# A change to a kernel

A Trainium2 kernel in raw Bass. Each change is traced through the code before it is run; then its result is given, and at the end why.

## The inputs

From the reference program:

~~~python
D_MODEL = 1024
BATCH = 1
SEQ = 512
DEPTH = 1
DEC_BATCH = 8
DEC_SEQ = 8
PAST_LEN = 4096
PAGE_SIZE = 128
GLA_HEADS = 4
GLA_DK = (D_MODEL // 2) // GLA_HEADS
GLA_DV = D_MODEL // GLA_HEADS
GLA_GATE_RANK = 16
GLA_TAU = 16.0
HGRN_EXPAND = 128
HGRN_HEADS = D_MODEL // HGRN_EXPAND
HGRN_DV = D_MODEL // HGRN_HEADS
LB_FLOOR = 1e-20
D_FF = ((8 * D_MODEL // 3 + 255) // 256) * 256
CHUNK = 64
EPS = 1e-6
SPLIT_SIZES = (
    GLA_HEADS * GLA_DK,
    GLA_HEADS * GLA_DK,
    GLA_HEADS * GLA_DV,
    GLA_HEADS * GLA_DV,
    GLA_GATE_RANK,
    HGRN_HEADS * HGRN_EXPAND,
    HGRN_HEADS * HGRN_EXPAND,
    HGRN_HEADS * HGRN_DV,
    HGRN_HEADS * HGRN_DV,
    D_MODEL,
    D_MODEL,
)
D_IN = sum(SPLIT_SIZES)
kernel_name = "gla_hgrn2_parallel_decoder_step"
_drawn_inputs = setup_inputs
def setup_inputs(seed: int = 0) -> dict:
    key = jax.random.key(seed)
    ks = jax.random.split(key, 16)
    f32 = jnp.float32
    nrm = lambda k, s, sc: jax.random.normal(k, s, f32) * sc
    gain = lambda k, s: 1.0 + 0.05 * jax.random.normal(k, s, f32)
    return {
        "x_prompt": nrm(ks[0], (BATCH, SEQ, D_MODEL), 1.0),
        "x_sample": nrm(ks[1], (DEC_BATCH, DEC_SEQ, D_MODEL), 1.0),
        "state_gla": nrm(ks[2], (DEPTH, DEC_BATCH, GLA_HEADS, GLA_DK, GLA_DV), 0.5),
        "state_hgrn": nrm(ks[3], (DEPTH, DEC_BATCH, HGRN_HEADS, HGRN_EXPAND, HGRN_DV), 0.5),
        "norm_mix_pre": gain(ks[4], (DEPTH, D_MODEL)),
        "norm_mix_post": gain(ks[5], (DEPTH, D_MODEL)),
        "norm_ffn_pre": gain(ks[6], (DEPTH, D_MODEL)),
        "norm_ffn_post": gain(ks[7], (DEPTH, D_MODEL)),
        "w_in": nrm(ks[8], (DEPTH, D_MODEL, D_IN), D_MODEL ** -0.5),
        "gla_w_lr2": nrm(ks[9], (DEPTH, GLA_GATE_RANK, GLA_HEADS * GLA_DK), GLA_GATE_RANK ** -0.5),
        "gla_b_lr": nrm(ks[10], (DEPTH, GLA_HEADS * GLA_DK), 0.1),
        "gla_onorm": gain(ks[11], (DEPTH, GLA_DV)),
        "hgrn_lb": nrm(ks[12], (DEPTH, HGRN_HEADS * HGRN_EXPAND), 0.5),
        "hgrn_onorm": gain(ks[13], (DEPTH, HGRN_DV)),
        "w_out": nrm(ks[14], (DEPTH, D_MODEL, D_MODEL), D_MODEL ** -0.5),
        "w_ffn_in": nrm(jax.random.fold_in(ks[15], 0), (DEPTH, D_MODEL, 2 * D_FF), D_MODEL ** -0.5),
        "w_ffn_out": nrm(jax.random.fold_in(ks[15], 1), (DEPTH, D_FF, D_MODEL), D_FF ** -0.5),
    }
def setup_inputs(seed=0):
    import zlib
    import numpy as np
    out = dict(_drawn_inputs(seed))
    spreads = {}
    factors = {}
    for name, (base, spread) in spreads.items():
        noise = np.random.default_rng([zlib.crc32(name.encode()), seed]).standard_normal(out[name].shape)
        drawn = base * np.exp(spread * noise) if base else spread * noise
        out[name] = __import__('jax').numpy.asarray(drawn.astype(out[name].dtype))
    for name, factor in factors.items():
        out[name] = (out[name] * factor).astype(out[name].dtype)
    return out
~~~

## The kernel

This version passes the check below. Parts that the changes do not touch are left out, as marked.

~~~python
from contextlib import ExitStack
import concourse.bass as bass
import concourse.mybir as mybir
ALU = mybir.AluOpType
ACT = mybir.ActivationFunctionType
F32 = mybir.dt.float32
F32R = mybir.dt.float32r
I32 = mybir.dt.int32
P = 128
D = 1024
KT = D // P
TP, NB, SL = 512, 8, 8
TS = NB * SL
T = TP + TS
HT = T // 2
C = 128
NC = TP // C
NT = NC + 1
GH, HH = 4, 8
GR, DVG = 16, 256
FF = 2816
FT = FF // P
EPS = 1e-6
TAU = 16.0
LEVELS = (1, 2, 4, 8, 16, 32, 64)
NL = len(LEVELS)
G = GH
ENDS = [0]
for _w in (512, 512, 1024, 1024, GR, 1024, 1024, 1024, 1024, 1024, 1024):
    ENDS.append(ENDS[-1] + _w)
GQ, GK, GV, GG, GLR, HQ, HF, HI, HG, GA, GB = ENDS[:-1]
UNITS = [(HF, 256, 0), (HF, 256, 1), (GK, 128, 0), (GQ, 128, 0), (HQ, 256, 0), (HQ, 256, 1),
         (GV, 256, 0), (GV, 256, 1), (HI, 256, 0), (HI, 256, 1),
         (GA, 256, 0), (GG, 256, 0), (GA, 256, 1), (GG, 256, 1),
         (GB, 256, 0), (HG, 256, 0), (GB, 256, 1), (HG, 256, 1)]
NU = len(UNITS)
GATE0 = 10
# ... lines 38 to 44 stand in the diff
         16: ["o0", "o1", "ss0", "o2"], 17: ["ss1", "o3", "ss2", "norm0", "norm1", "norm2", "ss3"]}
STEPS = [s for n in range(NU) for s in AFTER.get(n, [])]
NR = len(STEPS)
STEP = {name: r for r, name in enumerate(STEPS)}
assert NR % 2 == 0
def build(nc, x_prompt, x_sample, state_gla, state_hgrn, norm_mix_pre, norm_mix_post, norm_ffn_pre,
          norm_ffn_post, w_in, gla_w_lr2, gla_b_lr, gla_onorm, hgrn_lb, hgrn_onorm, w_out, w_ffn_in,
          w_ffn_out, y_prompt, y_sample, gla_prompt, gla_sample, hgrn_prompt, hgrn_sample):
    keep = ExitStack()
    def sb(name, shape, dt=F32, on=None):
        return (on or keep).enter_context(nc.sbuf_tensor(name, shape, dt))
    def sem(name):
        return keep.enter_context(nc.semaphore(name))
    x_hi = sb("x_hi", [P, KT, T], F32R)
    x_lo = sb("x_lo", [P, KT, T], F32R)
    w_raw_t = sb("w_raw_t", [P, NRAW, KT, P])
    w_hi_t = sb("w_hi_t", [P, NSPL, KT, P], F32R)
    w_lo_t = sb("w_lo_t", [P, NSPL, KT, P], F32R)
    ident = sb("ident", [P, P])
    eps_c = sb("eps_c", [P, 1])
    one_c = sb("one_c", [P, 1])
    gain = sb("gain", [P, 2, KT])
    stat = sb("stat", [P, 2, NT])
    h_t = sb("h_t", [P, NT, D])
    ps = keep.enter_context(nc.psum_tensor("ps", [P, 8, 512], F32))
    def proj(u):
        return ps[:, 2 * (u % 2):2 * (u % 2) + 2, 0:HT]
    def slot(r):
        return ps[:, 4 + 2 * (r % 2):6 + 2 * (r % 2), :].rearrange("p a b -> p (a b)")
    def halves(ap):
        return ap.rearrange("p (a b) -> p a b", a=2)
    w_raw = [sem(f"w_raw{i}") for i in range(NRAW)]
    w_hi = sem("w_hi")
    w_lo = sem("w_lo")
    unit_done = sem("unit_done")
    unit_free = sem("unit_free")
# ... lines 81 to 85 left out
    x_in = [sem(f"x_in{c}") for c in range(NT)]
# ... lines 87 to 111 left out
    o_sq = sem("o_sq")
    rst = sem("rst")
    merged_s = sem("merged_s")
    m_hi = sem("m_hi")
    v2 = lambda w: w.rearrange("o (k p) n -> p (o k) n", p=P)
    win_v, wout_v, wf1_v, wf2_v = v2(w_in), v2(w_out), v2(w_ffn_in), v2(w_ffn_out)
    xp_v = x_prompt.rearrange("o (c p) d -> c p (o d)", p=P)
    xs_v = x_sample.rearrange("b t d -> (b t) d")
    yp_v = y_prompt.rearrange("o (c p) d -> c p (o d)", p=P)
    ys_v = y_sample.rearrange("b t d -> (b t) d")
    tok = lambda c: P if c < NC else TS
    gla_v = lambda t: t.rearrange("o b h k v -> k (o b h) v").rearrange("k (b h) v -> k h b v", h=GH)
    hgrn_v = lambda t: t.rearrange("o b h k v -> k (o b h) v").rearrange("k (b h) v -> k h b v", h=HH)
    head = lambda t, i: t[:, bass.ds(i, 1), :, :].rearrange("k o b v -> k (o b) v")
    def held(eng, scratch, s, value):
        eng.wait_ge(s, value)
# ... lines 128 to 133 stand in the diff
        nc.scalar.activation(w_hi_t[:, u % NSPL, 0:nk, :], w_raw_t[:, u % NRAW, 0:nk, :],
                             ACT.Copy).then_inc(w_hi, 1)
    def split_lo(u, nk=KT):
        nc.vector.tensor_tensor(w_lo_t[:, u % NSPL, 0:nk, :], w_raw_t[:, u % NRAW, 0:nk, :],
                                w_hi_t[:, u % NSPL, 0:nk, :].bitcast(F32), ALU.subtract).then_inc(w_lo, 1)
    def unit_passes(u, out, hi, lo, nk=KT, first=True, last=True, ready=None):
        todo = [(w, x, k) for k in range(nk) for w, x in ((w_lo_t, hi), (w_hi_t, lo), (w_hi_t, hi))]
        for i, (w, x, k) in enumerate(todo):
            if ready is not None and i % 3 == 0:
                ready(k)
            for q in range(2):
                m = nc.tensor.matmul(out[:, q, :], w[:, u % NSPL, k, :], x(k, q),
                                     start=first and i == 0, stop=last and i == len(todo) - 1)
        return m
    xh = lambda k, q: x_hi[:, k, q * HT:(q + 1) * HT]
    xl = lambda k, q: x_lo[:, k, q * HT:(q + 1) * HT]
    merged_stack = ExitStack()
    merged = sb("merged", [P, KT, T], F32, merged_stack)
    sa = ExitStack()
    A = lambda name, shape, dt=F32: sb(name, shape, dt, sa)
    Z = A("Z", [P, 3, T])
    L4 = A("L4", [P, 4, T])
    T3 = A("T3", [P, 3, T])
    B = A("B", [P, 3, T])
    Q = A("Q", [P, 3, T])
    K = A("K", [P, 3, T])
    Am = A("Am", [P, NC * 3, C])
    As = A("As", [TS, 3, TS])
    v_t = A("v_t", [P, NT, 4 * P])
    k_t = A("k_t", [P, NT, 3 * P])
    sp_t = A("sp_t", [P, NC, 4 * P])
    ssg = h_t[:, 0:2, :].rearrange("p a (b v) -> p (a b) v", v=DVG)
    ssh = h_t[:, 2:4, :].rearrange("p a (b h v) -> p (a b) h v", h=2, v=P)
    Gt = A("Gt", [P, 4, T])
    E2 = A("E2", [P, 2, T])
    glr = A("glr", [GR, T])
# ... lines 170 to 175 left out
    rowm = A("rowm", [TS, NB])
# ... lines 177 to 181 left out
    dec = A("dec", [P, 3, NC + NB])
    k_flat = k_t[:, :, :].rearrange("p a b -> p (a b)")
    kblk = [t[:, :, :].rearrange("p a b -> p (a b)")[0:TS, 0:NB * P].rearrange("p (b d) -> p b d", b=NB)
            for t in (T3, B, T3)]
    over, at = {1: Z[:, :, :]}, 0
    for L in (2, 4, 8, 16, 32, 64, 128):
        blocks = (T if L <= SL else TP) // L
        over[L] = B[:, :, :].rearrange("p a b -> p (a b)")[:, at:at + 3 * blocks].rearrange("p (h n) -> p h n", h=3)
        at += 3 * blocks
    assert at <= 3 * T
    xt = [h_t[:, c, :] for c in range(NT)]
    square = v_t[:, :, :].rearrange("p a b -> p (a b)")[:, 0:D]
# ... lines 194 to 198 left out
    with block:
        @block.sync
        def _(sp):
            for c in range(NT):
                sp.dma_start(xt[c][0:tok(c), :], xp_v[c] if c < NC else xs_v).then_inc(x_in[c], 16)
# ... lines 204 to 207 left out
            with nc.sync.Fori(0, G) as j:
                j18 = sp.snap(j * NU)
                for n, (col, width, t) in enumerate(UNITS):
                    first = (j * (width // P) + (col // P + t)) * P + col % P
                    sp.wait_ge(w_lo, j18 + (n + 1))
                    load_unit(sp, n + 1, win_v[:, :, bass.ds(first, P)])
            for u in range(UB, UB + 2):
                sp.wait_ge(w_lo, u)
                load_unit(sp, u, wout_v[:, :, (u - UB) * P:(u - UB + 1) * P])
            sp.wait_ge(w_lo, UB + 2)
        @block.gpsimd
        def _(pool):
# ... lines 220 to 224 left out
            for t in (ident, ones, mask, rowm, pool_w):
                ins = nc.gpsimd.memset(t[:], 0.0 if t is ident else 1.0)
                ins.then_inc(consts, 1)
# ... lines 228 to 249 left out
            pool.wait_ge(turned, KT)
# ... lines 251 to 254 left out
            def store_states(j, heads=2):
                hold(sp_s, j * 2 + 2)
                pool.dma_start(gla_prompt.rearrange("o b h k v -> k (o b h) v")[:, bass.ds(j, 1), :],
                               sp_t[:, NC - 1:NC, 0:DVG]).then_inc(st_out, 16)
                pool.dma_start(hgrn_prompt.rearrange("o b h k v -> k (o b h) v")[:, bass.ds(2 * j, 2), :],
                               sp_t[:, NC - 1, DVG:2 * DVG].rearrange("k (h v) -> k h v", h=2)).then_inc(st_out, 16)
# ... lines 261 to 272 left out
        def _(act):
            scratch = act.alloc_register("act_scratch")
# ... lines 275 to 283 left out
            act.activation(stat[:, 1, :], stat[:, 1, :], ACT.Exp, scale=-0.5).then_inc(squared, 1)
            for u in range(2):
                act.wait_ge(w_raw[u % NRAW], loaded(u))
                split_hi(u)
            for k in range(KT):
# ... lines 289 to 291 left out
                act.activation(x_hi[:, k, :], turn_slot(ps, k)[:, 0:T], ACT.Copy, scale=gain[:, 0, k:k + 1]).then_inc(x_hi_s, 1)
            act.wait_ge(w_raw[2 % NRAW], loaded(2))
            split_hi(2)
            act.wait_ge(lb_d, 1)
            act.activation(lb[:, 1, :], lb[:, 1, :], ACT.Exp).then_inc(lb_a, 1)
            act.wait_ge(lb_d, 2)
            act.activation(lb[:, 5, :], lb[:, 5, :], ACT.Ln, scale=-1.0, bias=one_c[:, :]).then_inc(lb_a, 1)
            act.wait_ge(unit_done, 1)
            act.activation(halves(glr[:, :]), proj(0)[0:GR], ACT.Copy).then_inc(unit_free, 1)
            with nc.scalar.Fori(0, G) as j:
# ... lines 302 to 306 left out
                def freed(ins, name):
                    ins.then_inc(step_free[STEP[name] % 2], 1)
                def evacuate(n):
                    hold(unit_done, j18 + (n + 2))
                    src = proj(n + 1)
                    if n < 2:
                        if n == 0:
                            hold(merged_s, j + 1)
                        act.activation(halves(Z[:, 1 + n, :]), src, ACT.Copy).then_inc(unit_free, 1)
                    elif n == 2:
                        act.activation(halves(K[:, 0, :]), src, ACT.Copy).then_inc(unit_free, 1)
                    elif n < 6:
                        act.activation(halves(Q[:, n - 3, :]), src, ACT.Copy,
                                       scale=float(P) ** -0.5 if n == 3 else 1.0).then_inc(unit_free, 1)
                    elif n < GATE0:
                        act.activation(halves(Gt[:, n - 6, :]), src, ACT.Copy).then_inc(unit_free, 1)
                    elif n % 2 == 0:
                        hold(gate_s, j * 4 + ((n - GATE0) // 2 + 1))
                        act.activation(halves(E2[:, 0, :]), src, ACT.Sigmoid).then_inc(unit_free, 1)
                    else:
                        act.activation(halves(E2[:, 1, :]), src, ACT.Sigmoid)
                        act.activation(halves(Gt[:, (n - GATE0) // 2, :]), src, ACT.Copy).then_inc(unit_free, 1)
                def spread(h):
                    for b in range(NB):
                        ins = act.activation(kblk[h][:, b, :], k_t[0:TS, NC, h * P:(h + 1) * P], ACT.Copy, scale=rowm[:, b:b + 1])
                    ins.then_inc(kblk_s, 1)
# ... lines 333 to 337 left out
                def turn_v(d):
# ... lines 339 to 341 left out
                    ins = act.activation(v_t[0:TS, NC, d * P:(d + 1) * P], s[0:TS, TP:TP + P], ACT.Copy)
                    freed(ins, f"v{d}")
                act.preload_act_table_set("natural_log_exp_and_others")
                for n in range(NU):
# ... lines 346 to 352 left out
                    if n == 2:
# ... lines 354 to 362 left out
                        act.activation(T3[:, :, :], T3[:, :, :], ACT.Ln, bias=one_c[:, :]).then_inc(z_abs, 1)
# ... lines 364 to 398 left out
                for h in range(3):
                    step(f"norm{h}")
                    freed(act.activation(Z[:, h, :], slot(STEP[f"norm{h}"])[:, 0:T], ACT.Ln,
                                         scale=1.0 / (DVG if h == 0 else P), bias=eps_c[:, :]), f"norm{h}")
                    act.drain()
                    act.activation(Z[:, h, :], Z[:, h, :], ACT.Exp, scale=-0.5).then_inc(rst, 1)
            act.wait_ge(unit_done, UB)
            act.wait_ge(merged_s, G)
            for k in range(KT - 2):
                act.activation(x_hi[:, k, :], merged[:, k, :], ACT.Copy).then_inc(m_hi, 1)
        @block.vector
        def _(dve):
            dve.memset(eps_c[:, :], EPS)
            dve.memset(one_c[:, :], 1.0)
            dve.memset(stat[:, :, :], 1.0).then_inc(setup, 1)
            dve.drain().then_inc(w_lo, 1)
            dve.drain().then_inc(unit_free, 1)
# ... lines 416 to 420 left out
            for c in range(NT):
                dve.tensor_scalar(xt[c][0:tok(c), :], xt[c][0:tok(c), :], stat[0:tok(c), 1, c:c + 1], None, ALU.mult).then_inc(scaled, 1)
            dve.wait_ge(small, 16 * 6)
            for k in range(KT):
                dve.wait_ge(x_hi_s, k + 1)
                dve.scalar_tensor_tensor(x_lo[:, k, :], turn_slot(ps, k)[:, 0:T], gain[:, 0, k:k + 1],
                                         x_hi[:, k, :].bitcast(F32), ALU.mult, ALU.subtract).then_inc(x_lo_s, 1)
                if k in (KT - 4, KT - 1):
                    u = (KT - 4, KT - 1).index(k)
                    dve.wait_ge(w_hi, u + 1)
                    split_lo(u)
            dve.wait_ge(w_hi, 3)
            split_lo(2)
            dve.tensor_tensor(lb[:, 1, :], gain[:, 1, :], gain[:, 1, :], ALU.subtract).then_inc(lb_d, 1)
# ... lines 435 to 446 left out
            with nc.vector.Fori(0, G) as j:
# ... lines 448 to 451 left out
                def freed(ins, name):
                    ins.then_inc(step_free[STEP[name] % 2], 1)
# ... lines 454 to 457 left out
                def block_decays():
# ... lines 459 to 464 left out
                    dve.tensor_copy(dec[:, :, NC:NC + NB], over[SL][:, :, TP // SL:T // SL]).then_inc(dec_s, 1)
                def level_next(i):
# ... lines 467 to 469 left out
                    if 2 * L > SL:
# ... lines 471 to 474 left out
                        first, behind = two[:, :, :, 0:1], two[:, :, :, 1:2]
                    else:
# ... lines 477 to 479 left out
                        first, behind = two[:, :, 0:1], two[:, :, 1:2]
                    dve.tensor_tensor(qf, qf, first.broadcast_to(shape), ALU.mult)
                    ins = dve.tensor_tensor(kf, kf, behind.broadcast_to(shape), ALU.mult)
                    ins.then_inc(lvl if i < NL - 1 else qs, 1)
                def level_take(i):
# ... lines 485 to 491 left out
                    ins = dve.copy_predicated(
# ... lines 493 to 495 left out
                    if L <= 4:
                        n = TS // 2 // L
                        o = 3 * NC * C // 2
                        ins = dve.copy_predicated(
# ... lines 500 to 503 left out
                def diagonal(i):
                    step(f"diag{i}")
                    s = slot(STEP[f"diag{i}"])
                    if i < 2:
                        ins = dve.tensor_tensor(Am[:, 6 * i:6 * i + 6, :], s[:, 0:6 * C].rearrange("p (h t) -> p h t", t=C),
                                                ident[:, :].rearrange("p (o t) -> p o t", o=1).broadcast_to([P, 6, C]), ALU.mult)
                    else:
                        ins = dve.tensor_tensor(As[:, :, :], s[0:TS, 0:3 * TS].rearrange("p (h t) -> p h t", t=TS),
                                                ident[0:TS, 0:TS].rearrange("p (o t) -> p o t", o=1).broadcast_to([TS, 3, TS]), ALU.mult)
                    freed(ins, f"diag{i}")
                def gate(t):
# ... lines 515 to 517 left out
                    dve.scalar_tensor_tensor(Gt[:, t, :], Gt[:, t, :], onm[:, min(t, 2):min(t, 2) + 1], E2[:, 0, :],
                                             ALU.mult, ALU.mult).then_inc(gate_s, 1)
                dve.tensor_copy(wlr[:, :], wlr4[:, bass.ds(j * P, P)]).then_inc(lbj_s, 1)
                dve.tensor_copy(blr[:, :], blr4[:, bass.ds(j, 1)]).then_inc(lbj_s, 1)
                for a, b in ((0, 5), (1, 4)):
                    dve.tensor_copy(lbj[:, a, :], lb[:, b, bass.ds(2 * j, 2)]).then_inc(lbj_s, 1)
                dve.drain()
                for n in range(NU):
                    if 8 <= n < 8 + NL:
                        level_next(n - 8)
                    dve.wait_ge(w_hi, j18 + (n + 4))
                    split_lo(n + 3)
                    if n == 3:
# ... lines 531 to 533 left out
                        dve.tensor_tensor(K[:, 1:3, :], L4[:, 1:3, :], Z[:, 1:3, :], ALU.subtract).then_inc(l_dve, 1)
# ... lines 535 to 540 left out
                    if n == 7:
# ... lines 542 to 544 left out
                        dve.tensor_tensor(Q[:, :, :], Q[:, :, :], Z[:, :, :], ALU.mult).then_inc(lvl, 1)
# ... lines 546 to 551 left out
                    if n == 16:
                        dve.wait_ge(st_in, j * 48 + 48)
                        dve.memset(tick[:, :], 0.0)
                        for i in range(2):
# ... lines 556 to 558 left out
                            for c in (2 * i, 2 * i + 1):
                                dS = s[:, (c % 2) * 4 * P:(c % 2 + 1) * 4 * P]
                                if c == 0:
                                    ins = dve.tensor_copy(sp_t[:, 0, :], dS)
                                else:
                                    if c != 2:
                                        dve.drain()
                                    for h, (a, b) in enumerate(((0, 256), (256, 384), (384, 512))):
                                        ins = dve.scalar_tensor_tensor(sp_t[:, c, a:b], sp_t[:, c - 1, a:b], dec[:, h, c:c + 1],
# ... lines 568 to 570 left out
                def sample_states(i):
# ... lines 572 to 574 left out
                    for b in (range(4 * i, 4 * i + 4) if i < 2 else range(NB)):
                        st = ssg[:, b, :] if h == 0 else ssh[:, b, h - 1, :]
                        ins = dve.scalar_tensor_tensor(st, st, dec[:, h, NC + b:NC + b + 1],
# ... lines 578 to 593 left out
                dve.tensor_tensor(merged[:, bass.ds(2 * j, 2), :], L4[:, 0:2, :], L4[:, 2:4, :], ALU.add).then_inc(merged_s, 1)
                sample_states(3)
        @block.tensor
        def _(pe):
# ... lines 598 to 607 left out
            pe.wait_ge(w_lo, 2)
            pe.wait_ge(x_lo_s, KT - 3)
            unit_passes(0, proj(0), xh, xl, ready=lambda k: pe.wait_ge(x_lo_s, k + 1)).then_inc(unit_done, 1)
            with nc.tensor.Fori(0, G) as j:
# ... lines 612 to 615 left out
                def do_step(name):
# ... lines 617 to 666 left out
                    elif name[0] == "o":
                        d = int(name[1:])
                        h = head_of[d]
                        cols = slice(d * P, (d + 1) * P)
# ... lines 671 to 700 left out
                for n in range(NU):
                    pe.wait_ge(unit_free, j18 + (n + 1))
                    pe.wait_ge(w_lo, j18 + (n + 3))
                    unit_passes(n + 1, proj(n + 1), xh, xl).then_inc(unit_done, 1)
# ... lines 705 to 728 left out
    with nc.Block() as block:
        @block.sync
        def _(sp):
            sp.dma_start(head(hgrn_v(hgrn_sample), HH - 1), last_head).then_inc(st_last, 16)
            for u in range(UB + 2, UC + 2):
                sp.wait_ge(w_lo, u)
                src = wout_v[:, :, (u - UB) * P:(u - UB + 1) * P] if u < UC else wf1_v[:, :, (u - UC) * FF:(u - UC) * FF + P]
                load_unit(sp, u, src)
                if u == UB + 4:
                    sp.wait_ge(st_out, 80 * G - 16)
                    sp.wait_ge(st_last, 16)
                    for c in range(NT):
                        sp.dma_start(h_t[0:tok(c), c, :], xp_v[c] if c < NC else xs_v).then_inc(h_in, 16)
                    sp.dma_start(g_post[:, :], norm_mix_post.partition_broadcast(P).rearrange("p o d -> p (o d)")).then_inc(h_in, 16)
                    sp.dma_start(g_pre[:, :], norm_ffn_pre.partition_broadcast(P).rearrange("p o d -> p (o d)")).then_inc(h_in, 16)
        @block.scalar
        def _(act):
            for k in range(KT - 2, KT):
                act.activation(x_hi[:, k, :], merged[:, k, :], ACT.Copy).then_inc(m_hi, 1)
            for u in range(UB, UC):
                act.wait_ge(w_raw[(u + 2) % NRAW], loaded(u + 2))
                act.wait_ge(unit_done, u)
                split_hi(u + 2)
                act.wait_ge(unit_done, u + 1)
                act.activation(halves(mt[:, u - UB, :]), proj(u), ACT.Copy).then_inc(unit_free, 1)
            def rms(c, src, done):
                n = tok(c)
                act.activation(msq[0:n, :], src, ACT.Square, accum_out=stat[0:n, 0, c:c + 1])
                act.drain()
                act.activation(stat[0:n, 1, c:c + 1], stat[0:n, 0, c:c + 1], ACT.Ln, scale=1.0 / D, bias=eps_c[0:n, :])
                act.drain()
                act.activation(stat[0:n, 1, c:c + 1], stat[0:n, 1, c:c + 1], ACT.Exp, scale=-0.5).then_inc(done, 1)
            for i in range(NT + 2):
                if i < NT:
                    act.wait_ge(m_tok, i + 1)
                    rms(i, tok_slot(ps, i)[0:tok(i), :], m_rms)
                if 1 <= i <= NT:
                    act.wait_ge(h_s, i)
                    rms(i - 1, h_t[0:tok(i - 1), i - 1, :], h_rms)
                if i >= 2:
                    c = i - 2
                    act.wait_ge(h_turn, c + 1)
                    act.activation(x_hi[:, :, c * P:c * P + tok(c)], turned_tile(c), ACT.Copy).then_inc(f_hi, 1)
        @block.vector
        def _(dve):
            for k in range(KT):
                dve.wait_ge(m_hi, k + 1)
                dve.tensor_tensor(x_lo[:, k, :], merged[:, k, :], x_hi[:, k, :].bitcast(F32), ALU.subtract).then_inc(m_lo, 1)
            for u in range(UB, UC):
                dve.wait_ge(w_hi, u + 3)
                split_lo(u + 2)
            dve.wait_ge(h_in, 16 * (NT + 2))
            for i in range(NT + 2):
                if i < NT:
                    n, half = tok(i), hn[0:tok(i), i % 3, :]
# ... lines 784 to 786 left out
                    dve.scalar_tensor_tensor(half, tok_slot(ps, i)[0:n, :], stat[0:n, 1, i:i + 1], g_post[0:n, :],
                                             ALU.mult, ALU.mult).then_inc(m_half, 1)
                    dve.drain()
                    dve.tensor_tensor(h_t[0:n, i, :], h_t[0:n, i, :], half, ALU.add).then_inc(h_s, 1)
                if 1 <= i <= NT:
                    c = i - 1
                    n = tok(c)
                    dve.wait_ge(h_rms, c + 1)
                    dve.scalar_tensor_tensor(hn[0:n, c % 3, :], h_t[0:n, c, :], stat[0:n, 1, c:c + 1], g_pre[0:n, :],
                                             ALU.mult, ALU.mult).then_inc(hn_s, 1)
                if i >= 2:
                    c = i - 2
                    dve.wait_ge(f_hi, c + 1)
                    cols = slice(c * P, c * P + tok(c))
                    dve.tensor_tensor(x_lo[:, :, cols], turned_tile(c), x_hi[:, :, cols].bitcast(F32), ALU.subtract).then_inc(f_lo, 1)
        @block.tensor
        def _(pe):
            for u in range(UB, UC):
                pe.wait_ge(unit_free, u)
                pe.wait_ge(w_lo, u + 2)
                unit_passes(u, proj(u), xh, xl,
                            ready=(lambda k: pe.wait_ge(m_lo, k + 1)) if u == UB else None).then_inc(unit_done, 1)
            def turn_m(c):
                if c >= 4:
                    pe.wait_ge(f_lo, c - 3)
                for k in range(KT):
                    m = nc.tensor.transpose(tok_slot(ps, c)[0:tok(c), k * P:(k + 1) * P], mt[:, k, c * P:c * P + tok(c)], ident[:, :])
                m.then_inc(m_tok, 1)
            pe.wait_ge(unit_free, UC + 1)
            for c in range(4):
                turn_m(c)
            for c in range(NT):
                n = tok(c)
                if c == 2:
                    turn_m(4)
                pe.wait_ge(m_half, c + 1)
                pe.wait_ge(hn_s, c + 1)
                for k in range(KT):
                    m = nc.tensor.transpose(tok_slot(ps, c)[:, k * P:k * P + n], hn[0:n, c % 3, k * P:(k + 1) * P], ident[0:n, 0:n])
# ... lines 826 to 837 stand in the diff
    LOOPS = (FT - 1) // PAIRS
# ... lines 839 to 845 stand in the diff
                    first = sp.snap(i * (PAIRS * P) + ((n // 2 + 1) * P + n % 2 * FF))
                    sp.wait_ge(w_lo, i6 + (UC + 2 + n))
# ... lines 848 to 854 stand in the diff
            act.reg_mov(scratch, 0)
            def pair(i6, i3, p):
                for n in (2 * p, 2 * p + 1):
                    held(act, scratch, w_raw[(UC + n + 2) % NRAW], loaded(UC + n + 2, i3))
                    held(act, scratch, unit_done, i6 + (UC + n))
                    split_hi(UC + n + 2, KT)
                    held(act, scratch, unit_done, i6 + (UC + n + 1))
                    if n % 2 == 0:
                        held(act, scratch, ff_l, i3 + (p + 1))
                        act.activation(halves(fe[:, 0, :]), proj(UC + n), ACT.Sigmoid)
                        act.activation(halves(fa[:, 0, :]), proj(UC + n), ACT.Copy).then_inc(unit_free, 1)
                        act.drain().then_inc(ff_a, 1)
            with nc.scalar.Fori(0, LOOPS) as i:
                i6 = act.snap(i * 2 * PAIRS)
                i3 = act.snap(i * PAIRS)
                act.preload_act_table_set("sigmoid_and_others")
                for p in range(PAIRS):
                    pair(i6, i3, p)
            pair(2 * PAIRS * LOOPS, PAIRS * LOOPS, 0)
        @block.vector
        def _(dve):
            dve.memset(fe[:, :, 0:1], 0.0).then_inc(ff_l, 1)
            def pair(i6, i3, p, row):
                for n in (2 * p, 2 * p + 1):
                    dve.wait_ge(w_hi, i6 + (UC + n + 3))
                    split_lo(UC + n + 2)
                dve.wait_ge(ff_a, i3 + (p + 1))
                dve.tensor_tensor(fa[:, 0, :], fa[:, 0, :], fe[:, 0, :], ALU.mult)
                dve.drain()
                dve.wait_ge(unit_done, i6 + (UC + 2 * p + 2))
                dve.tensor_tensor(halves(fe[:, 0, :]), halves(fa[:, 0, :]), proj(UC + 2 * p + 1), ALU.mult).then_inc(unit_free, 1)
# ... lines 886 to 892 stand in the diff
                for p in range(PAIRS):
                    pair(i6, i3, p, bass.ds(i * PAIRS + p, 1))
            pair(2 * PAIRS * LOOPS, PAIRS * LOOPS, 0, slice(FT - 1, FT))
        @block.tensor
        def _(pe):
            def pair(i6, p):
                for n in (2 * p, 2 * p + 1):
                    pe.wait_ge(unit_free, i6 + (UC + n))
                    pe.wait_ge(w_lo, i6 + (UC + n + 2))
                    unit_passes(UC + n, proj(UC + n), xh, xl).then_inc(unit_done, 1)
            with nc.tensor.Fori(0, LOOPS) as i:
                i6 = pe.snap(i * 2 * PAIRS)
                for p in range(PAIRS):
# ... lines 906 to 1061 stand in the diff
def turn_slot(ps, k):
    return ps[:, 2 * (k % 4):2 * (k % 4) + 2, :].rearrange("p a b -> p (a b)")
def tok_slot(ps, c):
    return ps[:, 2 * (c % 4):2 * (c % 4) + 2, :].rearrange("p a b -> p (a b)")
_INS = ["x_prompt", "x_sample", "state_gla", "state_hgrn", "norm_mix_pre", "norm_mix_post", "norm_ffn_pre",
        "norm_ffn_post", "w_in", "gla_w_lr2", "gla_b_lr", "gla_onorm", "hgrn_lb", "hgrn_onorm", "w_out",
        "w_ffn_in", "w_ffn_out"]
_BY_FEATURE = ("norm_mix_pre", "gla_b_lr", "gla_onorm", "hgrn_lb", "hgrn_onorm")
_OUTS = [((1, 512, 1024), "float32"), ((8, 8, 1024), "float32"), ((1, 1, 4, 128, 256), "float32"),
         ((1, 8, 4, 128, 256), "float32"), ((1, 1, 8, 128, 128), "float32"), ((1, 8, 8, 128, 128), "float32")]
def kernel(**inputs):
    import numpy as _np
    import concourse.bacc as _bacc
    from concourse import mybir as _mybir
    from concourse.bass_utils import run_bass_kernel_spmd as _run
    nc = _bacc.Bacc("TRN2", target_bir_lowering=False, num_devices=1)
    arrays, args = {}, []
    for name in _INS:
        a = inputs[name]
        if name in _BY_FEATURE:
            a = _np.asarray(a).reshape(-1, 128).T
# ... lines 1083 to 1085 left out
    for i, (shape, dtype) in enumerate(_OUTS):
# ... lines 1087 to 1091 left out
~~~

## The check

Each version is built for the chip and then run in the instruction-level simulator with its race detector on. The run must end, and the outputs must be finite and agree with the reference within bounds. A version can fail by a data race, a semaphore race, a deadlock, NaN or inf, wrong values, a read of memory that it has not written, or a refusal by the build. The simulator fills memory that was never written with NaN and refuses most reads of bytes that still belong to an earlier tile.

## Change 1, to the kernel above

~~~diff
--- before.py
+++ after.py
@@ -38,7 +38,11 @@
 UB = 1 + G * NU
 UC = UB + D // P
 UD = UC + 2 * FT
-KCUT = ((0, 8), (8, 8), (16, 6))
+HALF = D // 2
+KPAIRS = FT // 2
+ND = 2 * KPAIRS
+ORDER = (NC, 0, 1, 2, 3)
+F_BANK = {(0, 4): 4, (0, 0): 5, (0, 1): 6, (0, 2): 7, (0, 3): 2, (1, 4): 3, (1, 0): 0, (1, 1): 1, (1, 2): 4, (1, 3): 5}
 NRAW, NSPL = 2, 3
 AFTER = {1: ["decay"], 6: ["diag0", "diag1", "diag2"], 7: ["level0", "v0"], 8: ["level1", "v1"], 9: ["level2", "v2"],
          10: ["level3", "v3"], 11: ["level4"], 12: ["level5"], 13: ["level6"], 14: ["kt0", "kt1"], 15: ["ds0", "ds1"],
@@ -128,6 +132,12 @@
         eng.reg_alu(scratch, scratch, 1, ALU.add)
     def load_unit(eng, u, src, nk=KT):
         eng.dma_start(w_raw_t[:, u % NRAW, 0:nk, :], src).then_inc(w_raw[u % NRAW], 16)
+    def rows(t):
+        return t.rearrange("p k n -> p (k n)").rearrange("p (a n) -> p a n", a=2)
+    def load_rows(eng, n):
+        u, (half, kp) = UD + n, divmod(n, KPAIRS)
+        eng.dma_start(rows(w_raw_t[:, u % NRAW, :, :]),
+                      wf2_v[:, 2 * kp:2 * kp + 2, half * HALF:(half + 1) * HALF]).then_inc(w_raw[u % NRAW], 16)
     def loaded(u, more=0):
         return more * 16 + 16 * (u // NRAW + 1)
     def split_hi(u, nk=KT):
@@ -826,12 +836,11 @@
                 m.then_inc(h_turn, 1)
     sbk.close()
     merged_stack.close()
-    act_hi = sb("act_hi", [P, FT, T], F32R)
-    act_lo = sb("act_lo", [P, FT, T], F32R)
+    act_t = sb("act_t", [P, FT, 2 * T], F32R)
+    act_hi, act_lo_s, act_lo = act_t[:, :, 0:T], act_t[:, :, T:T + TS], act_t[:, :, T + TS:2 * T]
     sc = ExitStack()
     fe = sb("fe", [P, 2, T], F32, sc)
     fa = sb("fa", [P, 2, T], F32, sc)
-    hs_out = sem("hs_out")
     ff_a = sem("ff_a")
     ff_l = sem("ff_l")
     PAIRS = 3
@@ -839,7 +848,6 @@
     with nc.Block() as block:
         @block.sync
         def _(sp):
-            sp.dma_start(ys_v, h_t[0:TS, NC, :]).then_inc(hs_out, 16)
             with nc.sync.Fori(0, LOOPS) as i:
                 i6 = sp.snap(i * 2 * PAIRS)
                 for n in range(2 * PAIRS):
@@ -848,7 +856,7 @@
                     load_unit(sp, UC + 2 + n, wf1_v[:, :, bass.ds(first, P)])
             for n in range(2):
                 sp.wait_ge(w_lo, UD + n)
-                load_unit(sp, UD + n, wf2_v[:, KCUT[n][0]:KCUT[n][0] + KCUT[n][1], 0:P], KCUT[n][1])
+                load_rows(sp, n)
         @block.scalar
         def _(act):
             scratch = act.alloc_register("act_scratch_c")
@@ -886,7 +894,8 @@
                 dve.drain()
                 dve.tensor_copy(act_hi[:, row, :], fe[:, 0:1, :])
                 dve.drain()
-                dve.tensor_tensor(act_lo[:, row, :], fe[:, 0:1, :], act_hi[:, row, :].bitcast(F32), ALU.subtract).then_inc(ff_l, 1)
+                dve.tensor_tensor(act_lo[:, row, :], fe[:, 0:1, 0:TP], act_hi[:, row, 0:TP].bitcast(F32), ALU.subtract)
+                dve.tensor_tensor(act_lo_s[:, row, :], fe[:, 0:1, TP:T], act_hi[:, row, TP:T].bitcast(F32), ALU.subtract).then_inc(ff_l, 1)
             with nc.vector.Fori(0, LOOPS) as i:
                 i6 = dve.snap(i * 2 * PAIRS)
                 i3 = dve.snap(i * PAIRS)
@@ -906,156 +915,155 @@
                     pair(i6, p)
             pair(2 * PAIRS * LOOPS, 0)
     sc.close()
-    part = sb("part", [P, KT, NT])
-    junk = x_lo[:, 0:NT, 0:P]
-    f_t = sb("f_t", [P, T])
-    f_main = sb("f_main", [P, NC, D])
-    f_tok = [f_main[:, c, :] for c in range(NC)] + [h_t[:, NC, :]]
-    h_back = w_raw_t[:, 0, :, :].rearrange("p k n -> p (k n)")
-    h_tok = [h_t[:, c, :] for c in range(NC)] + [h_back]
-    g_last = w_raw_t[:, 1, :, :].rearrange("p k n -> p (k n)")
+    part = sb("part", [P, 2, NT])
+    junk = x_lo[:, 0, 0:HALF]
+    f_half = sb("f_half", [P, NT, HALF])
+    f_two = sb("f_two", [P, 2, HALF])
+    g_last = sb("g_last", [P, D])
+    f_raw = w_raw_t[:, :, :, :].rearrange("p s k n -> p (s k n)").rearrange("p (t n) -> p t n", n=HALF)
+    f_back = [f_raw[:, c, :] for c in range(NC)] + [f_two[:, 0, :]]
     g_in = sem("g_in")
-    h_back_s = sem("h_back_s")
+    f_done = sem("f_done")
+    f_free = sem("f_free")
+    s_lo = sem("s_lo")
+    s_sum = sem("s_sum")
     sq_s = sem("sq_s")
     sum_s = sem("sum_s")
-    ft_s = sem("ft_s")
-    ft_turn = sem("ft_turn")
-    ft_tok = sem("ft_tok")
     y_rms = sem("y_rms")
-    y_s = sem("y_s")
+    y_back = sem("y_back")
+    y_scaled = sem("y_scaled")
+    y_front = sem("y_front")
     y_out = sem("y_out")
-    TILES = 2
-    NCUT = len(KCUT)
-    BODY = TILES * NCUT
-    LOOPD = KT // TILES
+    def f_bank(half, t):
+        return ps[:, F_BANK[half, t], :]
     with nc.Block() as block:
         @block.sync
         def _(sp):
-            def loads(i6, col, ns):
-                for n in ns:
-                    k0, nk = KCUT[n % NCUT]
-                    where = col(n // NCUT)
-                    sp.wait_ge(w_lo, i6 + (UD + n))
-                    load_unit(sp, UD + n, wf2_v[:, k0:k0 + nk, where], nk)
-            with nc.sync.Fori(0, LOOPD - 1) as i:
-                i6 = sp.snap(i * BODY)
-                loads(i6, lambda t: bass.ds(sp.snap(i * (TILES * P) + t * P), P), range(2, BODY + 2))
-            i6 = (LOOPD - 1) * BODY
-            loads(i6, lambda t: slice((LOOPD - 1) * TILES * P + t * P, (LOOPD - 1) * TILES * P + (t + 1) * P), range(2, BODY))
-            sp.wait_ge(hs_out, 16)
-            sp.wait_ge(w_lo, UD + KT * NCUT)
-            sp.dma_start(g_last, norm_ffn_post.partition_broadcast(P).rearrange("p o d -> p (o d)")).then_inc(g_in, 16)
-            sp.wait_ge(w_lo, UD + KT * NCUT + 1)
-            sp.dma_start(h_back[0:TS, :], ys_v).then_inc(h_back_s, 16)
-            sp.wait_ge(h_back_s, 16)
-            for c in range(NT):
-                sp.wait_ge(y_s, c + 1)
-                sp.dma_start(yp_v[c] if c < NC else ys_v, f_tok[c][0:tok(c), :]).then_inc(y_out, 16)
-            sp.wait_ge(y_out, 16 * NT)
+            sp.dma_start(g_last[:, :], norm_ffn_post.partition_broadcast(P).rearrange("p o d -> p (o d)")).then_inc(g_in, 16)
+            for n in range(2, ND):
+                sp.wait_ge(w_lo, UD + n)
+                load_rows(sp, n)
+            for i, t in enumerate(ORDER):
+                n = tok(t)
+                out = yp_v[t] if t < NC else ys_v
+                sp.wait_ge(y_front, i + 1)
+                sp.dma_start(out[:, 0:HALF], f_half[0:n, t, :]).then_inc(y_out, 16)
+                sp.wait_ge(y_back, i + 1)
+                sp.dma_start(out[:, HALF:D], f_back[t][0:n, :]).then_inc(y_out, 16)
+            sp.wait_ge(y_out, 2 * 16 * NT)
         @block.gpsimd
         def _(pool):
             pool.wait_ge(st_out, 80 * G - 16)
+            for i, t in enumerate(ORDER):
+                n = tok(t)
+                pool.wait_ge(y_scaled, i + 1)
+                nc.gpsimd.tensor_tensor(f_half[0:n, t, :], f_half[0:n, t, :], h_t[0:n, t, 0:HALF], ALU.add).then_inc(y_front, 1)
         @block.scalar
         def _(act):
-            scratch = act.alloc_register("act_scratch_d")
-            act.reg_mov(scratch, 0)
-            def body(i6, i3, i2, last, tile):
-                for n in range(BODY):
-                    if not last or n < BODY - 2:
-                        held(act, scratch, w_raw[(UD + n + 2) % NRAW], loaded(UD + n + 2, i3))
-                        held(act, scratch, unit_done, i6 + (UD + n))
-                        split_hi(UD + n + 2, KCUT[(n + 2) % NCUT][1])
-                    if n % NCUT == NCUT - 1:
-                        m = n // NCUT
-                        held(act, scratch, unit_done, i6 + (UD + n + 1))
-                        held(act, scratch, ft_tok, i2 + (m + 2))
-                        act.activation(halves(f_t[:, :]), proj(m), ACT.Copy).then_inc(ft_s, 1)
-                    if n == NCUT + 1:
-                        squares(i2, 0, tile)
-                squares(i2, 1, tile)
-            def squares(i2, m, tile):
-                act.drain()
-                held(act, scratch, ft_turn, i2 + (m + 1))
-                for c in range(NT):
-                    n = tok(c)
-                    ins = act.activation(junk[0:n, c, :], slot(m)[0:n, c * P:(c + 1) * P], ACT.Square,
-                                         accum_out=part[0:n, tile(m), c:c + 1])
-                ins.then_inc(sq_s, 1)
-            with nc.scalar.Fori(0, LOOPD - 1) as i:
-                body(act.snap(i * BODY), act.snap(i * (BODY // NRAW)), act.snap(i * TILES), False, lambda m: bass.ds(i * TILES + m, 1))
             act.preload_act_table_set("natural_log_exp_and_others")
-            body((LOOPD - 1) * BODY, (LOOPD - 1) * BODY // NRAW, (LOOPD - 1) * TILES, True,
-                 lambda m: slice((LOOPD - 1) * TILES + m, (LOOPD - 1) * TILES + m + 1))
-            act.wait_ge(sum_s, 1)
-            act.activation(stat[:, 1, :], stat[:, 0, :], ACT.Ln, scale=1.0 / D, bias=eps_c[:, :])
-            act.drain()
-            act.activation(stat[:, 1, :], stat[:, 1, :], ACT.Exp, scale=-0.5).then_inc(y_rms, 1)
+            def squares(half):
+                for i, t in enumerate(ORDER):
+                    n = tok(t)
+                    src = f_bank(half, t)
+                    if t < NC and not (half == 0 and t == NC - 1):
+                        act.wait_ge(f_done, 4 * half + i + 1)
+                    elif t < NC:
+                        act.wait_ge(unit_done, UD + KPAIRS)
+                    else:
+                        act.wait_ge(f_done, 4 * half + 1)
+                        act.activation(f_two[0:TS, 1, :], src[TS:2 * TS, :], ACT.Copy).then_inc(s_lo, 1)
+                        act.wait_ge(s_sum, half + 1)
+                        src = f_half[:, t, :] if half == 0 else f_two[:, 0, :]
+                    act.activation(junk[0:n, :], src[0:n, :], ACT.Square, accum_out=part[0:n, half, t:t + 1]).then_inc(sq_s, 1)
+                    if half == 1:
+                        act.wait_ge(sum_s, i + 1)
+                        act.activation(stat[0:n, 1, t:t + 1], stat[0:n, 0, t:t + 1], ACT.Ln, scale=1.0 / D, bias=eps_c[0:n, :])
+                        act.drain()
+                        act.activation(stat[0:n, 1, t:t + 1], stat[0:n, 1, t:t + 1], ACT.Exp, scale=-0.5).then_inc(y_rms, 1)
+                        act.drain()
+                        act.activation(f_half[0:n, t, :], f_half[0:n, t, :], ACT.Copy, scale=stat[0:n, 1, t:t + 1]).then_inc(y_scaled, 1)
+            for n in range(ND):
+                if n + 2 < ND:
+                    u = UD + n + 2
+                    act.wait_ge(w_raw[u % NRAW], loaded(u))
+                    act.wait_ge(unit_done, u - 2)
+                    split_hi(u)
+                if n == KPAIRS - 1:
+                    squares(0)
+            squares(1)
         @block.vector
         def _(dve):
-            dve.memset(part[:, :, :], 0.0)
-            for _ in range(2):
-                dve.drain().then_inc(ft_tok, 1)
-            def body(i6, i2, last, tile):
-                for n in range(BODY):
-                    if not last or n < BODY - 2:
-                        dve.wait_ge(w_hi, i6 + (UD + n + 3))
-                        split_lo(UD + n + 2, KCUT[(n + 2) % NCUT][1])
-                    if n == NCUT + 1:
-                        take(i2, 0, tile)
-                if last:
-                    dve.wait_ge(g_in, 16)
+            def first_half():
+                for i, t in enumerate(ORDER):
+                    n = tok(t)
+                    if t == NC:
+                        dve.wait_ge(s_lo, 1)
+                        dve.tensor_tensor(f_half[0:n, t, :], f_bank(0, t)[0:n, :], f_two[0:n, 1, :], ALU.add).then_inc(s_sum, 1)
+                        dve.wait_ge(sq_s, 1)
+                        dve.tensor_tensor(f_half[0:n, t, :], f_half[0:n, t, :], g_last[0:n, 0:HALF], ALU.mult).then_inc(f_free, 1)
+                    else:
+                        dve.wait_ge(sq_s, i + 1)
+                        dve.tensor_tensor(f_half[:, t, :], f_bank(0, t), g_last[:, 0:HALF], ALU.mult).then_inc(f_free, 1)
+            def second_half():
+                for i, t in enumerate(ORDER):
+                    n = tok(t)
+                    if t == NC:
+                        dve.wait_ge(s_lo, 2)
+                        dve.tensor_tensor(f_two[0:n, 0, :], f_bank(1, t)[0:n, :], f_two[0:n, 1, :], ALU.add).then_inc(s_sum, 1)
+                    dve.wait_ge(sq_s, NT + i + 1)
+                    dve.tensor_tensor(stat[0:n, 0, t:t + 1], part[0:n, 0, t:t + 1], part[0:n, 1, t:t + 1], ALU.add).then_inc(sum_s, 1)
+                    src = f_bank(1, t) if t < NC else f_two[:, 0, :]
+                    dve.tensor_tensor(f_back[t][0:n, :], src[0:n, :], g_last[0:n, HALF:D], ALU.mult)
                     dve.drain()
-                    done = D - P
-                    dve.tensor_tensor(f_main[:, :, 0:done], f_main[:, :, 0:done],
-                                      g_last[:, 0:done].rearrange("p (o v) -> p o v", o=1).broadcast_to([P, NC, done]), ALU.mult)
-                    dve.tensor_tensor(f_tok[NC][0:TS, 0:done], f_tok[NC][0:TS, 0:done], g_last[0:TS, 0:done], ALU.mult)
-                take(i2, 1, tile, last)
-            dve.wait_ge(hs_out, 16)
-            def take(i2, m, tile, gained=False):
-                dve.wait_ge(sq_s, i2 + (m + 1))
-                s = slot(m)
-                if not gained:
-                    dve.tensor_copy(f_main[:, :, tile(m)], s[:, 0:TP].rearrange("p (c v) -> p c v", c=NC))
-                    dve.tensor_copy(f_tok[NC][0:TS, tile(m)], s[0:TS, TP:TP + P]).then_inc(ft_tok, 1)
-                    return
-                g = g_last[:, tile(m)]
-                dve.tensor_tensor(f_main[:, :, tile(m)], s[:, 0:TP].rearrange("p (c v) -> p c v", c=NC),
-                                  g.rearrange("p (o v) -> p o v", o=1).broadcast_to([P, NC, P]), ALU.mult)
-                dve.tensor_tensor(f_tok[NC][0:TS, tile(m)], s[0:TS, TP:TP + P], g[0:TS], ALU.mult).then_inc(ft_tok, 1)
-            with nc.vector.Fori(0, LOOPD - 1) as i:
-                body(dve.snap(i * BODY), dve.snap(i * TILES), False, lambda m: bass.ds(i * (TILES * P) + m * P, P))
-            base = (LOOPD - 1) * TILES * P
-            body((LOOPD - 1) * BODY, (LOOPD - 1) * TILES, True, lambda m: slice(base + m * P, base + (m + 1) * P))
-            dve.tensor_reduce(stat[:, 0, :], part[:, :, :].rearrange("p m c -> p c m"), mybir.AxisListType.X, ALU.add).then_inc(sum_s, 1)
-            dve.wait_ge(h_back_s, 16)
-            dve.wait_ge(y_rms, 1)
-            for c in range(NT):
-                n = tok(c)
-                dve.scalar_tensor_tensor(f_tok[c][0:n, :], f_tok[c][0:n, :], stat[0:n, 1, c:c + 1], h_tok[c][0:n, :],
-                                         ALU.mult, ALU.add).then_inc(y_s, 1)
+                    dve.wait_ge(y_rms, i + 1)
+                    dve.scalar_tensor_tensor(f_back[t][0:n, :], f_back[t][0:n, :], stat[0:n, 1, t:t + 1], h_t[0:n, t, HALF:D],
+                                             ALU.mult, ALU.add).then_inc(y_back, 1)
+            dve.wait_ge(g_in, 16)
+            for n in range(ND):
+                if n + 2 < ND:
+                    dve.wait_ge(w_hi, UD + n + 3)
+                    split_lo(UD + n + 2)
+                if n == KPAIRS - 1:
+                    first_half()
+            second_half()
         @block.tensor
         def _(pe):
-            def turn(i2, m):
-                pe.wait_ge(ft_s, i2 + (m + 1))
-                for c in range(NT):
-                    ins = nc.tensor.transpose(slot(m)[0:tok(c), c * P:(c + 1) * P], f_t[:, c * P:c * P + tok(c)], ident[:, :])
-                ins.then_inc(ft_turn, 1)
-            def body(i6, i2):
-                for n in range(BODY):
-                    m, cut = divmod(n, NCUT)
-                    k0, nk = KCUT[cut]
-                    pe.wait_ge(w_lo, i6 + (UD + n + 2))
-                    if cut == 0:
-                        pe.wait_ge(ft_tok, i2 + (m + 1))
-                    unit_passes(UD + n, proj(m), lambda k, q: act_hi[:, k0 + k, q * HT:(q + 1) * HT],
-                                lambda k, q: act_lo[:, k0 + k, q * HT:(q + 1) * HT], nk,
-                                first=(cut == 0), last=(cut == NCUT - 1)).then_inc(unit_done, 1)
-                    if m == 1 and cut == 0:
-                        turn(i2, 0)
-                turn(i2, 1)
-            with nc.tensor.Fori(0, LOOPD - 1) as i:
-                body(pe.snap(i * BODY), pe.snap(i * TILES))
-            body((LOOPD - 1) * BODY, (LOOPD - 1) * TILES)
+            def tile(n, t, kks, first, last):
+                u = UD + n
+                half = n // KPAIRS
+                hi, lo = rows(w_hi_t[:, u % NSPL, :, :]), rows(w_lo_t[:, u % NSPL, :, :])
+                todo = []
+                for kk in kks:
+                    k = 2 * (n % KPAIRS) + kk
+                    if t < NC:
+                        cols = slice(t * P, (t + 1) * P)
+                        todo += [(act_hi[:, k, cols], lo[:, kk, :]), (act_lo[:, k, cols], hi[:, kk, :]), (act_hi[:, k, cols], hi[:, kk, :])]
+                    else:
+                        both = act_t[:, k, TP:T + TS]
+                        todo += [(both, lo[:, kk, :]), (both, hi[:, kk, :])]
+                for i, (x, w) in enumerate(todo):
+                    m = nc.tensor.matmul(f_bank(half, t), x, w, start=first and i == 0, stop=last and i == len(todo) - 1)
+                return m
+            for n in range(ND - 2):
+                pe.wait_ge(w_lo, UD + n + 2)
+                for i, t in enumerate(ORDER):
+                    if n == 0 and t == NC - 1:
+                        pe.wait_ge(unit_free, UD + 1)
+                    if n == KPAIRS and t == 2:
+                        pe.wait_ge(f_free, 1)
+                    if n == KPAIRS and t == 3:
+                        pe.wait_ge(f_free, 2)
+                    m = tile(n, t, (0, 1), n % KPAIRS == 0, n == KPAIRS - 1)
+                    if i == NT - 1:
+                        m.then_inc(unit_done, 1)
+                    elif n == KPAIRS - 1:
+                        m.then_inc(f_done, 1)
+            pe.wait_ge(w_lo, UD + ND)
+            for i, t in enumerate(ORDER):
+                tile(ND - 2, t, (0, 1), False, False)
+                if i == 0:
+                    pe.wait_ge(w_lo, UD + ND + 1)
+                tile(ND - 1, t, (0, 1), False, True).then_inc(f_done, 1)
     keep.close()
 CONSTS = 5 + 1 + 2 * NL + 2
 SETUP = 1
~~~

### Trace

1. Hunks in order.
 - Constants: `KCUT` goes; `HALF`=512, `KPAIRS`=11, `ND`=22, `ORDER`=(4,0,1,2,3) and `F_BANK` come.
 - Helpers `rows` and `load_rows` view one `w_raw_t` slot as [128,2,512].
 - `act_hi`/`act_lo` become views of one `act_t` [128,22,1152]; `hs_out` and its DMA go.
 - SP's loads of units UD and UD+1 use `load_rows`.
 - The single lo subtraction becomes two.
 - The last block is rewritten: `part`, `f_half`, `f_two`, `g_last`, `f_back` over `w_raw_t`, one PSUM bank per (half, token tile), new semaphores, and residual adds on GpSimd and Vector.

2. Constants by hand: UB=73, UC=81, UD=125. The old tail had 24 units and the new one has 22. Unit u uses raw slot u%2 and split slot u%3. `loaded(u)` counts 16 per load in its slot, and numbering continues through 124 to 125, so 125 lands in slot 1 at 16*63, as before. Every new load is one DMA, hence one +16.

3. Shapes. `wf2_v` is [128,22,1024]; `2*kp:2*kp+2` and a 512-column half give [128,2,512], equal to `rows(...)` of 8*128=1024 contiguous elements. n=0: k 0,1, half 0. n=10: k 20,21. n=11: half 1, k 0,1. n=21: k 20,21. `split_hi(u)` and `split_lo(u)` cover all 8*128, matching.

4. `act_t` layout: hi is 0:576, sample lo 576:640, prompt lo 640:1152. The two subtractions write 512 and 64 columns, which with hi fill the row. `both = act_t[:, k, TP:T + TS]` is 512:640, that is sample hi then sample lo: 128 stationary columns. Output rows 0:64 hold hi·(wlo+whi), rows 64:128 hold lo·(wlo+whi). Their sum is the product plus a harmless lo·lo term. Prompt tiles use the same three products as `unit_passes`.

5. Does row 21 exist when read? The last phase C pair splits units 125 and 126 before writing row 21. PE reads rows 20,21 at n=10 after `w_lo` ≥ 137, which unit 135 raises from Vector in the new block, behind the row. Rows 0,1 at n=0 were written in pairs 0 and 1, ahead of the splits in the last pair that raise `w_lo` to 127. Present.

6. Space, in bytes per partition: x_hi+x_lo 36864, raw 8192, hi+lo 24576, ident 512, h_t 20480, small ones about 112, act_t 101376: 192112. New tail: part 40, f_half 10240, f_two 4096, g_last 4096 = 18472, total 210584. The limit is about 212992. The removed tail was 160+2304+16384=18848 over the same base, so the demand falls by 376 bytes.

7. `part` and `f_half` take the space that `fe`/`fa` held, and `g_last`, placed behind them, is DMA'd at once. Is anything ordering it? The block end could. Printed passing code needs that end to be a barrier: block C's removed `sp.dma_start(ys_v, h_t[0:TS, NC, :])` read Vector's `h_t` with no wait, and SP's last visible wait in block B, on `w_lo`, precedes those writes. The same boundary separates the last `fe` read from the first writes of `part` and `f_half`. Pending state stores were awaited at `st_out, 80 * G - 16` in block B.

8. PSUM in half 0: banks 4,5,6,7,2. Units 123 and 124 occupy banks 2,3 and 0,1. `unit_free` starts with one drain, so 125 units freed give 126=UD+1, and PE waits exactly that before tile 3 takes bank 2. No later increment is needed.

9. PSUM in half 1: banks 3,0,1,4,5. Banks 3,0,1 are free since step 8. Bank 4 belonged to (0,4): `f_free` ≥ 1 rises at the gain multiply, after Scalar's copy of rows 64:128 and Vector's read of rows 0:64. Bank 5 belonged to (0,0): `f_free` ≥ 2 rises on Vector's read, itself after Square's `sq_s`. Each bank holds one group; the first matmul at n=0 or n=11 has start and writes 128x512, so its clearing hurts no other group.

10. Completion counts. At n=10 tiles 4,0,1,2 raise `f_done` to 1..4, and tile 3 raises `unit_done` to 136=UD+KPAIRS. Scalar waits 1,2,3,4 and 136. Half 1 raises `f_done` to 5..9, waited as `4 * half + i + 1` =5..9. `unit_done` ends at 145 after n=19; Scalar's largest wait is u-2=144. Enough.

11. Weight slots. First trip: split_hi(127) waits `unit_done` 125, so unit 124 has left slot 1. Middle, unit 137: waits 135, unit 134 done. Last, unit 146: waits 144, unit 143 done, slot 2. SP's load n waits `w_lo` ≥ UD+n, meaning unit UD+n-2 is split. PE's tail reads units 145 and 146 in slots 1 and 2 with waits 147 and 148, the final counts.

12. Can the half change deadlock? Before `squares(0)` both splitting engines have handled unit 137. PE can finish n=10 on units already split. Scalar copies on `f_done` 1, Vector adds on `s_lo`, Scalar squares on `s_sum`, Vector multiplies on `sq_s` and raises `f_free`. PE at n=11 needs unit 136 and these frees. No cycle appears.

13. Half 1, tile 4: Scalar rewrites `f_two[...,1,:]` after having seen `s_sum` 1, so the old read is over. Vector writes `f_two[...,0,:]`, Scalar squares it after `s_sum` 2, and Vector's multiply follows `sq_s` 6. Next `stat` 0 is written before `sum_s`, Ln and Exp have a drain between, and a second drain precedes the scaling Copy. Vector drains before reusing `f_back` and waits `y_rms`. These read-after-write pairs are all covered.

14. `f_half` is scaled by Scalar after only `sum_s`, though Vector wrote it in half 0. `sum_s` comes from a much later instruction of Vector's FIFO, with PE and Scalar exchanges between. GpSimd then waits `y_scaled`, SP waits `y_front`. `h_t` keeps all five tiles because the old overwrite of `h_t[:, NC, :]` is gone.

15. `part` has no memset now. Are unwritten bytes read? Accumulator outputs write 0:n and the add reads 0:n only; the old whole-width reduce is gone. Overwriting rather than adding is how block B's `rms` uses `stat`. `f_back` in `w_raw_t` starts after `w_hi` and the last split_lo, so loads and both readers are finished.

16. `junk` is now one region for all tiles, and the old `act.drain()` is gone. In half 0 tiles 0,1,2,3 write it back to back. Nobody reads it, so values cannot suffer. The Trainium skill page "TensorE: Matmul & The Clock Gate" calls Scalar's queue strict FIFO, and it does not say that same-engine write-write needs a wait. Whether the race detector objects is the residual doubt; phase A's `square` is also one region, but its lines are left out.

17. Operand legality: the moving operand is 512 fp32 wide, one bank. Vector's adds and multiplies take at most one PSUM input each. GpSimd touches only SBUF. The copy from partition 64 to 0 is a Scalar read of PSUM into SBUF. Two-SBUF-input Vector ops all start at partition 0.

18. Outputs: each tile stores columns 0:512 from `f_half` and 512:1024 from `f_back`, ten DMAs, `y_out` 160. Gains and residuals use the matching halves.

19. Weighing: values, counts, banks and space close. The riskiest new access is PE's reuse of banks 4 and 5, closed by `pe.wait_ge(f_free, 1)` and `pe.wait_ge(f_free, 2)`. Less firm is the undrained rewriting of `junk`, which would show as a data race if anything does. The forecast is a pass.

Verdict before the run: it passes the check (chance of passing: 75 in 100).

### Result

The version failed with a data race.

~~~text
RaceCondition: Single-core race (core 0)
WRITE(x_lo) without proper synchronization with prior op WRITE(x_lo) which is Activation instruction #573, but this WRITE is only synchronized with Activation instructions through #572.
Prior Instruction I-4367 : ACT Activation wait:S[s_sum]>=1 out=[dt.float32r@x_lo_set:[[4608, 64], [1, 512]], dt.float32@part_set+4:[[10, 64], [1, 1]]] in=[dt.float32@f_half_set+2048:[[2560, 64], [1, 512]], 0, 1, 0] func=ActivationFunctionType.Square  update:S[sq_s]++1
Current Instruction I-4369 : ACT Activation wait:S[f_done]>=2 out=[dt.float32r@x_lo_set:[[4608, 128], [1, 512]], dt.float32@part_set:[[10, 128], [1, 1]]] in=[dt.float32@ps_set+2560:[[4096, 128], [1, 512]], 0, 1, 0] func=ActivationFunctionType.Square  update:S[sq_s]++1
~~~

## Trying a fix

Step 16 found this. #573 is its Square of tile 4 into `junk`, followed by tile 0's Square after `f_done` ≥ 2; `s_sum` orders Scalar only through #572. A drain before each Square must order the shared `x_lo` writes, which also covers the later tiles.

~~~diff
--- before.py
+++ after.py
@@ -975,4 +975,5 @@
                         act.wait_ge(s_sum, half + 1)
                         src = f_half[:, t, :] if half == 0 else f_two[:, 0, :]
+                    act.drain()
                     act.activation(junk[0:n, :], src[0:n, :], ACT.Square, accum_out=part[0:n, half, t:t + 1]).then_inc(sq_s, 1)
                     if half == 1:
~~~

The drain makes each earlier Square finish before the next one writes `junk`, in both halves. It carries no semaphore increment and adds no memory, so every count and the space total stay as they were. It waits on Scalar's own work only, so no cycle arises. The other handoffs, through `f_two`, `f_half`, `part` and `f_back`, close on semaphores. What remains is a fault hidden behind the first, or values out of bounds. A pass is likely. Chance of passing: 85 in 100.

The patched version passed the check.

The run confirms that the drain orders the `junk` writes; the patched version was not run on a chip. It keeps every line of the change and cures the fault for the check. Only the drains before tiles 0 to 3 of half 0 are needed: in half 1 each Square already follows the one before it through `sq_s` and then `s_sum` or `sum_s`. The forecast's "close on semaphores" is false for `f_back`: its multiply and update also need `dve.drain()`.

## Why change 1 failed

The deciding rule comes from the message: a write over an earlier write needs synchronization, even when both are Activation instructions, and the wait for `f_done` ≥ 2 supplies none, because PE waits for no Square before it raises that count. Before the change, `junk[0:n, c, :]` gave each token tile its own columns, and each `squares` call began with `act.drain()`.

A chip should lose nothing: no printed line reads `junk`, `part` receives a separate column per Square, and neither order of the writes changes an output. No chip run shows it.

On a chip. Only the checker objects to this; by the code and the pages no harm to the result on a chip follows (not run).

The trace in hindsight. Step 16 reached the right lines and then set the point aside because nobody reads the bytes. That argues about values, while the check includes a race detector. The comparison with `square` rested on lines that were left out.

Printed code pointed the other way. `rms` has an `act.drain()` right after the Square that writes `msq`, so a drain stands before the next call writes it again. Step 16 also counted only tiles 0 to 3 of half 0 as back to back, although `ORDER` puts tile 4's Square directly in front of them, with only a PE count to wait for in between.

Step 19 named the reuse of banks 4 and 5 as the riskiest access and kept `junk` as a residual doubt, so the ranking was reversed. The space total of 210584, the `unit_done` and `w_lo` counts and the bank map hold on recount, and the patched version leaves them as they were.

To carry over. When a change folds per-tile scratch outputs into one region or drops a drain, check that each overlapping write on the same engine (TensorE's matmuls aside) is ordered after the previous one's completion by a drain or semaphore chain, even if nothing reads the scratch; a wait on another engine's unrelated count does not do it.
